# A change to a kernel

A Trainium2 kernel in raw Bass. Each change is traced through the code before it is run; then its result is given, and at the end why.

## The inputs

From the reference program:

~~~python
D_MODEL = 1024
BATCH = 1
SEQ = 512
DEPTH = 2
DEC_BATCH = 8
DEC_SEQ = 8
PAST_LEN = 4096
PAGE_SIZE = 128
CONV_WIDTH = 512
CONV_K = 3
RET_HEADS = 4
RET_DK = 128
RET_DV = 256
RET_QK_WIDTH = RET_HEADS * RET_DK
RET_V_WIDTH = RET_HEADS * RET_DV
RET_CHUNK = 128
MEM_LEN = 256
MEM_HEADS = 4
MEM_HEAD_DIM = 128
MEM_WIDTH = MEM_HEADS * MEM_HEAD_DIM
N_BRANCH = 3
D_FF = 4 * D_MODEL
ROPE_BASE = 10000.0
LN_EPS = 1e-5
GN_EPS = 1e-6
DEEPNORM_ALPHA = (2 * DEPTH) ** 0.25
DEEPNORM_BETA = (8 * DEPTH) ** -0.25
SPLITS = (CONV_WIDTH, CONV_WIDTH, CONV_WIDTH, RET_QK_WIDTH, RET_QK_WIDTH,
          RET_V_WIDTH, RET_V_WIDTH, MEM_WIDTH, N_BRANCH * D_MODEL)
IN_WIDTH = sum(SPLITS)
kernel_name = "hybrid_conv_retention_memory_deepnorm_step"
_drawn_inputs = setup_inputs
def setup_inputs(seed: int = 0) -> dict:
    key = jax.random.key(seed)
    ks = jax.random.split(key, 24)
    f32 = jnp.float32
    nrm = lambda k, shape, scale: jax.random.normal(k, shape, f32) * scale
    return {
        "x_prompt": nrm(ks[0], (BATCH, SEQ, D_MODEL), 1.0),
        "x_sample": nrm(ks[1], (DEC_BATCH, DEC_SEQ, D_MODEL), 1.0),
        "cache_mem_k": nrm(ks[2], (DEPTH, DEC_BATCH, MEM_LEN, MEM_HEADS, MEM_HEAD_DIM), 1.0),
        "cache_mem_v": nrm(ks[3], (DEPTH, DEC_BATCH, MEM_LEN, MEM_HEADS, MEM_HEAD_DIM), 1.0),
        "state_conv": nrm(ks[4], (DEPTH, DEC_BATCH, CONV_K - 1, CONV_WIDTH), 1.0),
        "state_ret": nrm(ks[5], (DEPTH, DEC_BATCH, RET_HEADS, RET_DK, RET_DV), RET_DK ** -0.5),
        "mem_prompt": nrm(ks[6], (BATCH, MEM_LEN, D_MODEL), 1.0),
        "w_in": nrm(ks[7], (DEPTH, D_MODEL, IN_WIDTH), D_MODEL ** -0.5),
        "b_gate": nrm(ks[8], (DEPTH, N_BRANCH * D_MODEL), 0.02),
        "conv_w": nrm(ks[9], (DEPTH, CONV_K, CONV_WIDTH), CONV_K ** -0.5),
        "ret_gn_g": 1.0 + nrm(ks[10], (DEPTH, RET_V_WIDTH), 0.02),
        "w_conv_out": nrm(ks[11], (DEPTH, CONV_WIDTH, D_MODEL), CONV_WIDTH ** -0.5),
        "w_ret_out": nrm(ks[12], (DEPTH, RET_V_WIDTH, D_MODEL), RET_V_WIDTH ** -0.5),
        "w_mem_out": nrm(ks[13], (DEPTH, MEM_WIDTH, D_MODEL), MEM_WIDTH ** -0.5),
        "w_out": nrm(ks[14], (DEPTH, D_MODEL, D_MODEL), DEEPNORM_BETA * D_MODEL ** -0.5),
        "w_mem_kv": nrm(ks[15], (DEPTH, D_MODEL, 2 * MEM_WIDTH), D_MODEL ** -0.5),
        "ln1_g": 1.0 + nrm(ks[16], (DEPTH, D_MODEL), 0.02),
        "ln1_b": nrm(ks[17], (DEPTH, D_MODEL), 0.02),
        "w_up": nrm(ks[18], (DEPTH, D_MODEL, D_FF), D_MODEL ** -0.5),
        "w_down": nrm(ks[19], (DEPTH, D_FF, D_MODEL), DEEPNORM_BETA * D_FF ** -0.5),
        "ln2_g": 1.0 + nrm(ks[20], (DEPTH, D_MODEL), 0.02),
        "ln2_b": nrm(ks[21], (DEPTH, D_MODEL), 0.02),
    }
def setup_inputs(seed=0):
    import zlib
    import numpy as np
    out = dict(_drawn_inputs(seed))
    spreads = {}
    factors = {'b_gate': 8.0, 'ret_gn_g': 8.0}
    for name, (base, spread) in spreads.items():
        noise = np.random.default_rng([zlib.crc32(name.encode()), seed]).standard_normal(out[name].shape)
        drawn = base * np.exp(spread * noise) if base else spread * noise
        out[name] = __import__('jax').numpy.asarray(drawn.astype(out[name].dtype))
    for name, factor in factors.items():
        out[name] = (out[name] * factor).astype(out[name].dtype)
    return out
~~~

## The kernel

This version passes the check below. Parts that the changes do not touch are left out, as marked.

~~~python
import numpy as np
import concourse.bass as bass
from concourse import mybir
F32 = mybir.dt.float32
F32R = mybir.dt.float32r
ALU = mybir.AluOpType
ACT = mybir.ActivationFunctionType
AX = mybir.AxisListType
DEPTH = 2
D = 1024
SEQ, NB, TS = 512, 8, 8
NS = NB * TS
N = NS + SEQ
HALF = N // 2
P = 128
KT = D // P
# ... lines 17 to 19 left out
ALPHA = (2 * DEPTH) ** 0.25
LN_EPS, GN_EPS = 1e-5, 1e-6
ATT_SCALE = P ** -0.5
RET_SCALE = DK ** -0.5
LOG_G = [float(np.log1p(-np.exp2(-5.0 - h))) for h in range(H)]
G_CHUNK = [float(np.exp(CHUNK * g)) for g in LOG_G]
G_TS = [float(np.exp(TS * g)) for g in LOG_G]
PAD = NB * (TS + 2) + SEQ + 2
C_CB, C_CC, C_CH, C_RQ, C_MQ, C_GATE = 0, 512, 1024, 1536, 4608, 5120
T_RQK, T_RV, T_RG, T_RO, T_KV, T_MQ, T_CC, T_CH, T_CB = 0, 8, 16, 24, 40, 48, 52, 56, 60
T_AM, T_WO, T_FF, TILES = 64, 96, 104, 168
STATE_RING = 6
GRP = NB // 2
# ... lines 33 to 38 stand in the diff
K_SIN = K_COS + N
K_DMP = K_SIN + N
K_DMS = K_DMP + H * P
K_QDP = K_DMS + H * NS
K_QDS = K_QDP + H * P
K_KDP = K_QDS + H * NS
K_KDS = K_KDP + H
K_ID = K_KDS + H * GRP
K_MEAN = K_ID + P
K_ALL = K_MEAN + P
# ... lines 49 to 72 left out
def layers(nc, xT, memT, kT_cache, v_cache, conv_state, ret_state, w_in, w_conv_out, w_ret_out,
           w_mem_out, w_out, w_mem_kv, w_up, w_down, vectors, table,
# ... lines 75 to 83 left out
    stage = place("stage", [P, 2, KT, 2 * P], F32)
    w_hi = place("w_hi", [P, RING, PIECE], F32R)
    w_lo = place("w_lo", [P, RING, PIECE], F32R)
# ... lines 87 to 93 left out
    rot4 = place("rot4", [P, 4, 2, HALF], F32, a_bhi)
# ... lines 95 to 102 left out
    S = place("S", [P, H, DV], F32, a_r + 8192)
# ... lines 104 to 140 left out
    relu4 = c_at("relu4", [P, 4, HALF], F32, 0)
    y = c_at("y", [P, KT, N], F32, 2 * N)
    shift = c_at("shift", [P, N], F32, 9728)
    racc, dacc, sqacc, var = (place(n, [P, N], F32, a_g + 4 * N * i)
                              for i, n in enumerate(("racc", "dacc", "sqacc", "var")))
    sq = place("sq", [P, 2, N], F32, a_g + 20 * N)
    table_sb = place("table_sb", [P, K_ALL], F32)
# ... lines 148 to 163 left out
    ident = table_sb[:, K_ID:K_ID + P]
    per_d = table_sb[:, K_MEAN:K_MEAN + P]
    def const3(first, a, b, p=P):
        return table_sb[0:p, first:first + a * b].rearrange("p (a b) -> p a b", a=a)
# ... lines 168 to 177 left out
    qb = nc.alloc_psum_tensor("qb", [P, 4, 512], F32)
    def pair(par):
        return gp[:, 2 * par:2 * par + 2, 0:HALF]
    COLS = (slice(0, HALF), slice(HALF, N))
    def halves(ap):
        return ap.rearrange("p (a b) -> p a b", a=2)
    sem = nc.alloc_semaphore
    split_done = sem("split_done")
    tile_done = sem("tile_done")
    pair_free = [sem(f"pair_free{i}") for i in range(2)]
    stage_full = [sem(f"stage_full{i}") for i in range(2)]
    hi_done = sem("hi_done")
    split_begun = sem("split_begun")
    side_full = [sem(f"side_full{i}") for i in range(4)]
# ... lines 192 to 198 stand in the diff
    oT_ready = sem("oT_ready")
    kv_full = [sem(f"kv_full{i}") for i in range(KV_RING)]
    kv_used = sem("kv_used")
    x_ready = [sem(f"x_ready{h}") for h in range(2)]
    half_done = sem("half_done")
    rot_a, rot_a_done = sem("rot_a"), sem("rot_a_done")
    relu_a, hidden_a = sem("relu_a"), sem("hidden_a")
    added_a = sem("added_a")
# ... lines 207 to 243 left out
    block_cm = nc.Block()
    block = block_cm.__enter__()
    @block.sync
    def _(sp):
        def load(l, t, half, src):
            sp.wait_ge(split_done, l * TILES + t + 2)
            rows = src.shape[0] * src.shape[1] // P
            sp.dma_start(stage[:, half, 0:rows, :], src.rearrange("l (k p) c -> p (l k) c", p=P)).then_inc(stage_full[half], 16)
# ... lines 252 to 259 stand in the diff
                four(l, j * 8 + T_RO + 4, w_ret_out, j * 512)
            with sp.Fori(0, 2) as j:
                four(l, j * 4 + T_KV, w_mem_kv, j * 512)
            four(l, T_MQ, w_in, C_MQ)
            four(l, T_CC, w_in, C_CC)
            with sp.Fori(0, 2) as j:
                four(l, j * 4 + T_CH, w_in, j * (C_CB - C_CH) + C_CH)
            for br, w in ((0, w_conv_out), (1, w_mem_out)):
                with sp.Fori(0, 4) as j:
                    load(l, j * 4 + T_AM + 16 * br, 0,
                         w_in[bass.ds(l, 1), :, bass.ds(j * 2 * P + C_GATE + 2 * D * br, 2 * P)])
                    load(l, j * 4 + T_AM + 16 * br + 2, 1, w[bass.ds(l, 1), :, bass.ds(j * 2 * P, 2 * P)])
            with sp.Fori(0, 2) as j:
                four(l, j * 4 + T_WO, w_out, j * 512)
            with sp.Fori(0, 4) as g:
                with sp.Fori(0, 2) as j:
                    four(l, g * 16 + j * 4 + T_FF, w_up, g * D + j * 512)
                with sp.Fori(0, 2) as j:
                    four(l, g * 16 + j * 4 + T_FF + 8, w_down, j * 512, bass.ds(g * D, D))
        for h in range(2):
            for k in range(KT):
                sp.wait_ge(y_ready[h], k + 1)
                sp.dma_start(yT[k * P:(k + 1) * P, COLS[h]], y[:, k, COLS[h]]).then_inc(y_out, 16)
        sp.wait_ge(y_out, 32 * KT)
        sp.wait_ge(km_out, 32 * DEPTH)
        sp.wait_ge(st_out, 16 * DEPTH)
        sp.wait_ge(tail_out, 16 * DEPTH)
        for i in range(STATE_RING):
            sp.wait_ge(s_out_done[i], 16 * state_loads(i) * DEPTH)
    @block.gpsimd
    def _(pool):
        pool.sem_inc(split_done, RING)
        def split_four(l, first, rows=(KT, KT)):
            n = l * TILES + first
            for s in range(RING):
                pool.wait_ge(tile_done, n + s + 1)
                if s % 2 == 0:
                    pool.wait_ge(stage_full[s // 2], l * (TILES * 4) + first * 4 + 16)
                pool.sem_inc(split_begun, 1)
                nk = rows[s // 2]
                raw = stage[:, s // 2, 0:nk, (s % 2) * P:(s % 2 + 1) * P]
                hi, lo = (w[:, s, 0:nk * P].rearrange("p (k c) -> p k c", k=nk) for w in (w_hi, w_lo))
                nc.gpsimd.tensor_scalar(hi, raw, 1.0, 1.0, ALU.mult, ALU.mult).then_inc(hi_done, 1)
                pool.wait_ge(hi_done, n + s + 1)
                for k in range(0, nk, 2):
                    ins = nc.gpsimd.tensor_tensor(lo[:, k:k + 2, :], raw[:, k:k + 2, :],
                                                  hi[:, k:k + 2, :].bitcast(F32), ALU.subtract)
                ins.then_inc(split_done, 1)
        def layer(l, last):
            with pool.Fori(0, T_AM // RING - 1) as it:
                split_four(l, it * RING + RING)
            with pool.Fori(0, (T_WO - T_AM) // RING) as it:
# ... lines 312 to 321 stand in the diff
        pe.sem_inc(tile_done, RING)
        def product(l, t, half_t, i, hi, lo, nk=KT, wait_k=None, within=None):
            pe.wait_ge(split_done, l * TILES + t + 1 + RING)
            pe.wait_ge(pair_free[i % 2], l * (TILES // 2) + half_t + 1)
            n, last = 0, None
            for k in range(nk):
                if wait_k is not None:
                    wait_k(k)
                for w, x in ((w_hi, hi), (w_hi, lo), (w_lo, hi)):
                    for half in range(2):
                        last = mm(gp[:, 2 * (i % 2) + half, 0:HALF], w[:, i % 4, k * P:(k + 1) * P],
# ... lines 333 to 337 left out
        def half_product(l, t, part):
            i = t % 2
            if part == 0:
                pe.wait_ge(split_done, l * TILES + t + 1 + RING)
                pe.wait_ge(pair_free[i], l * (TILES // 2) + t // 2 + 1)
            for k in range(part * KT // 2, (part + 1) * KT // 2):
                for n, (w, x) in enumerate(((w_hi, x_hi), (w_hi, x_lo), (w_lo, x_hi))):
                    for half in range(2):
                        last = mm(gp[:, 2 * i + half, 0:HALF], w[:, t % 4, k * P:(k + 1) * P],
                                  x[:, k, half * HALF:(half + 1) * HALF], start=(k == n == 0),
                                  stop=(k == KT - 1 and n == 2))
            if part == 1:
                last.then_inc(tile_done, 1)
        def half_rows(j, half, hi, lo, ks):
            for k in ks:
                for n, (w, x) in enumerate(((w_hi, hi), (w_hi, lo), (w_lo, hi))):
                    last = mm(gp[:, j, 0:HALF], w[:, j, k * P:(k + 1) * P], x(k, half), start=(k == n == 0),
                              stop=(k == KT - 1 and n == 2))
            return last
        def may_start_a(l, t, j):
# ... lines 358 to 363 stand in the diff
                pe.wait_ge(x_ready[0], x_count(l, t) + k + 1)
                for j in range(2):
                    last = half_rows(j, 0, *X, [k])
                    if k == KT - 1:
                        last.then_inc(half_done, 1)
                if k == KT // 2 - 1:
                    ks_between()
            for j in (2, 3):
                may_start_a(l, t, j)
                half_rows(j, 0, *X, range(KT)).then_inc(half_done, 1)
        def four_b(l, t, bank_free):
            for j in range(2):
                pe.wait_ge(bank_free, l * 4 + j + 1)
            for k in range(KT):
                pe.wait_ge(x_ready[1], x_count(l, t) + k + 1)
                for j in range(2):
                    last = half_rows(j, 1, *X, [k])
                    if k == KT - 1:
                        last.then_inc(tile_done, 1)
            for j in (2, 3):
                pe.wait_ge(bank_free, l * 4 + j + 1)
                half_rows(j, 1, *X, range(KT)).then_inc(tile_done, 1)
        def x_count(l, t):
            return l * 16 + (8 if t >= T_FF else 0)
        def closing_four(l, t, x, hi, lo):
            for j in range(4):
                may_start_a(l, t, j)
                half_rows(j, 0, hi, lo, range(KT)).then_inc(half_done, 1)
            for j in range(4):
                pe.wait_ge(added_a, l * 8 + 4 * x + j + 1)
                last = half_rows(j, 1, hi, lo, range(KT // 2))
                if j == 0:
                    norm_stats(l, x, 0)
                last = half_rows(j, 1, hi, lo, range(KT // 2, KT))
                last.then_inc(tile_done, 1)
        def tiles_of(buf, first=None):
            def get(k, half):
                if first is None:
                    return buf[:, k, half * HALF:(half + 1) * HALF]
                return buf[:, bass.ds(first + k, 1), half * HALF:(half + 1) * HALF].rearrange("p a b -> p (a b)")
            return get
        X = (tiles_of(x_hi), tiles_of(x_lo))
# ... lines 406 to 411 left out
        def average(bank, rows, start=True, stop=True):
            last = f32(qb[:, bank, 0:HALF], per_d, rows, start=start, stop=stop)
            if stop:
                last.then_inc(side_full[bank], 1)
        def norm_shift(l, x):
            pe.wait_ge(shift_sum, l * 2 + x + 1)
            for h in range(2):
                take(l, h, ("shift", x))
                average(h, racc[:, COLS[h]])
        def norm_stats(l, x, h):
            n, cols = l * 2 + x, COLS[h]
# ... lines 423 to 430 left out
            else:
                pe.wait_ge(pair_free[1], l * (TILES // 2) + (T_FF, TILES)[x] // 2 + 1)
# ... lines 433 to 439 left out
        for l in range(DEPTH):
            four_a(l, T_RQK, ks_between=lambda: norm_stats(l - 1, 1, 1) if l else None)
            four_b(l, T_RQK, rot_a)
            for i in range(4, 8):
                product(l, T_RQK + i, (T_RQK + i) // 2, i, *X)
            with pe.Fori(0, 2) as j:
                for i in (0, 2):
                    pe.wait_ge(split_done, l * TILES + j * 4 + T_RV + i + 2 + RING)
                    for t in (1, 2, 3, 4, 0):
                        first = 0 if t == 0 else NS + (t - 1) * P
                        if t == 1:
                            pe.wait_ge(pair_free[0], l * (TILES // 2) + j * 2 + (T_RV + i) // 2 + 1)
                        elif t == 0:
                            pe.wait_ge(pair_free[1], l * (TILES // 2) + j * 2 + (T_RV + i) // 2 + 1)
# ... lines 454 to 530 left out
            def sample_states(step, hp):
# ... lines 532 to 536 left out
                for h in (2 * hp, 2 * hp + 1):
                    for g in range(2):
                        rows = slice(g * GT, (g + 1) * GT)
# ... lines 540 to 549 left out
            pe.wait_ge(table_in, 16)
# ... lines 551 to 610 left out
            for i in range(4):
                t = T_KV + i
                pe.wait_ge(split_done, l * TILES + t + 1 + RING)
                pe.wait_ge(pair_free[i % 2], l * (TILES // 2) + t // 2 + 1)
# ... lines 615 to 621 left out
            for i in (0, 2):
                t = T_KV + 4 + i
                pe.wait_ge(split_done, l * TILES + t + 2 + RING)
                for m in range(2):
                    pe.wait_ge(pair_free[m], l * (TILES // 2) + t // 2 + 1)
# ... lines 627 to 756 left out
            def mlp(g, first=False, last=False):
# ... lines 758 to 760 left out
                for i in range(4 * first, 8):
                    product(l, g * 16 + T_FF + i, g * 8 + (T_FF + i) // 2, i, *X)
# ... lines 763 to 765 left out
                            within=(lambda: norm_shift(l, 1)) if last and i == SHIFT_TILES else None)
                if last:
                    closing_four(l, TILES - 4, 1, *B)
            mlp(0, first=True)
            with pe.Fori(1, 3) as g:
                mlp(g)
            mlp(3, last=True)
            if l == DEPTH - 1:
                norm_stats(l, 1, 1)
# ... lines 775 to 784 stand in the diff
            tile_is_done(act, l, t)
            ins = act_fn(halves(gate[:, i, :]), pair(i % 2), ACT.Sigmoid, bias=vcol(V_BG + br * KT + tile))
            free_pair(ins, i)
        for l in range(DEPTH):
            def turn(l, j, src, dst):
                act_fn(dst[:, 0], src(slice(0, P)), ACT.Copy)
                act_fn(dst[0:64, 1], src(slice(64, P)), ACT.Copy)
                return act_fn(dst[64:P, 1], src(slice(0, 64)), ACT.Copy)
            def rot_first_half(l, j):
                act.wait_ge(half_done, l * 16 + j + 1)
                act.wait_ge(rot_done, l * 8 + 2)
                turn(l, j, lambda p: gp[p, j, 0:HALF], rot4[:, j]).then_inc(rot_a, 1)
# ... lines 797 to 799 left out
            act.wait_ge(x_ready[1], l * 16 + 8)
# ... lines 801 to 803 left out
            for j in range(4):
                tile_is_done(act, l, T_RQK + j)
                act.wait_ge(rot_a_done, l * 4 + j + 1)
                turn(l, j, lambda p: gp[p, j, 0:HALF], rot4[:, j]).then_inc(rot_in, 1)
                act.wait_ge(rot_in, l * 8 + j + 1)
                act.sem_inc(pair_free[j // 2], 1)
            for i in range(4, 8):
                tile_is_done(act, l, T_RQK + i)
                act.wait_ge(rot_done, l * 8 + i + 1)
                turn(l, i, lambda p: gp[p, 2 * (i % 2):2 * (i % 2) + 2, 0:HALF],
                     rot[:, i % 2].rearrange("p c (a b) -> p c a b", a=2)).then_inc(rot_in, 1)
                act.wait_ge(rot_in, l * 8 + i + 1)
                act.sem_inc(pair_free[i % 2], 1)
# ... lines 817 to 822 left out
            for i in range(4):
                cols = slice(i * 2 * P, (i + 1) * 2 * P)
                act.wait_ge(values_done, l * 4 + i + 1)
                act_fn(v[:, 1:5, cols], gp[:, 0:2, :].rearrange("p a (b c) -> p (a b) c", b=2), ACT.Copy).then_inc(v_ready, 1)
                act.wait_ge(v_ready, l * 8 + 2 * i + 1)
                act.sem_inc(pair_free[0], 1)
                tile_is_done(act, l, T_RV + 2 * i + 1)
                act_fn(v[:, 0, cols], gp[:, 2, 0:2 * P], ACT.Copy).then_inc(v_ready, 1)
                act.wait_ge(v_ready, l * 8 + 2 * i + 2)
                act.sem_inc(pair_free[1], 1)
            def sigmoid(i):
                tile_is_done(act, l, T_RG + i)
                if i >= 2:
                    act.wait_ge(pair_free[i % 2], l * (TILES // 2) + (T_RG + i - 2) // 2 + 2)
                act_fn(halves(tmp[:, i % 2, :]), pair(i % 2), ACT.Sigmoid).then_inc(sig_in, 1)
            def root(c, n):
                act.wait_ge(var_in, l * 5 + c + 1)
                act_fn(sd[:, 0:n], ve[:, 0:n], ACT.Sqrt).then_inc(std_in, 1)
            act.wait_ge(vec_in, l * 16 + 16)
            act.wait_ge(rot_done, l * 8 + 8 + 2)
            def turned(c):
                for bank in (2, 3):
                    filled(act, l, bank, ("ot", c))
                    act_fn(oT[:, 4 * (bank - 2):4 * (bank - 1), NS + c * P:NS + (c + 1) * P],
                           qb[:, bank, :].rearrange("p (a b) -> p a b", a=4), ACT.Copy).then_inc(oT_ready, 1)
                    act.wait_ge(oT_ready, l * 8 + 2 * c + bank - 1)
                    act.sem_inc(side_free[bank], 1)
# ... lines 850 to 895 left out
            for i in range(4):
                if i == 0:
                    act.wait_ge(pair_free[1], l * (TILES // 2) + (T_RO + 7) // 2 + 2)
                gate_tile(l, T_RO + 8 + i, i, 1, 4 + i)
            for i in range(4):
                tile_is_done(act, l, T_KV + i)
                act_fn(km[:, i, :], gp[:, 2 * (i % 2), 0:ML], ACT.Copy).then_inc(km_ready, 1)
                act.wait_ge(km_ready, l * 8 + i + 1)
                act.sem_inc(pair_free[i % 2], 1)
            for i in (0, 2):
                tile_is_done(act, l, T_KV + 5 + i)
                for m in range(2):
                    act_fn(vm[:, m, i * P:(i + 2) * P], gp[:, 2 * m, 0:2 * P], ACT.Copy).then_inc(km_ready, 1)
                    act.wait_ge(km_ready, l * 8 + 4 + i + m + 1)
                    act.sem_inc(pair_free[m], 1)
            act.dma_start(kT_new[bass.ds(l, 1), :, :, :].rearrange("l p h m -> (l p) h m"), km[:, :, :]).then_inc(km_out, 16)
            act.dma_start(v_new[bass.ds(l, 1), :, :].rearrange("l (m p) c -> p (l m) c", p=P), vm[:, :, :]).then_inc(km_out, 16)
            for t0, buf, s in ((T_MQ, mq, mq_ready), (T_CC, cc, cc_in)):
                for i in range(4):
                    tile_is_done(act, l, t0 + i)
                    act_fn(halves(buf[:, i, :]), pair(i % 2), ACT.Copy).then_inc(s, 1)
                    act.wait_ge(s, l * 4 + i + 1)
                    act.sem_inc(pair_free[i % 2], 1)
# ... lines 919 to 921 left out
            def cache_in(i):
                src = (kT_cache[bass.ds(l, 1), i, :, :].rearrange("l p c -> (l p) c") if i < NB else
                       v_cache[bass.ds(l, 1), i - NB, :, :].rearrange("l (m p) c -> p (l m) c", p=P))
                dst = kv_slot(i) if i < NB else kv_slot(i).rearrange("p (m c) -> p m c", m=2)
                act.dma_start(dst, src).then_inc(kv_full[i % KV_RING], 16)
# ... lines 927 to 935 left out
            def conv_gate(n):
                t = T_AM + 4 * (n // 2) + n % 2
                if n >= 4:
                    act.wait_ge(pair_free[n % 2], l * (TILES // 2) + (t - 8 + 2) // 2 + 2)
# ... lines 940 to 950 left out
            def transposed(h):
                b0 = 2 * (h % 2)
                for m in range(2):
# ... lines 954 to 956 left out
                    act_fn(pT[:, m, :], qb[:, b0 + m, :], ACT.Copy).then_inc(side_free[b0 + m], 1)
# ... lines 958 to 977 left out
            for g in range(2):
                ins = act_fn(pr_s[:, g, :], qb[:, 3, g * ML:(g + 1) * ML], ACT.Exp, bias=nb[:, 0, g:g + 1],
                             scale=ATT_SCALE, accum_out=rs[:, 0, g:g + 1])
# ... lines 981 to 986 left out
            act_fn(ov[:, :], qb[:, 1, 0:2 * P], ACT.Copy).then_inc(side_free[1], 1)
# ... lines 988 to 991 left out
            for m in range(KT):
                if m == 0:
                    act.wait_ge(m_ready, l * 8 + 8)
                act_fn(r[:, m, :], x_hi[:, m, :].bitcast(F32), ACT.Copy, scale=ALPHA).then_inc(scaled_in, 1)
            def norm(x, start_next):
                n = l * 2 + x
                last = l == DEPTH - 1 and x == 1
# ... lines 999 to 1001 left out
                act_fn(halves(shift[:, :]), qb[:, 0:2, 0:HALF], ACT.Copy, scale=KT / SHIFT_TILES).then_inc(shift_in, 1)
                act.wait_ge(shift_in, n + 1)
                for bank in (0, 1):
                    act.sem_inc(side_free[bank], 1)
                for k in range(4):
# ... lines 1007 to 1009 left out
                    act_fn(sq[:, k % 2, :], r[:, k, :], ACT.Square).then_inc(sq_ready, 1)
                def square(h, k):
                    if h == 0:
                        act.wait_ge(added_a, n * 4 + k - 4 + 1)
                    else:
                        act.wait_ge(pair_free[(k - 4) // 2],
# ... lines 1016 to 1020 left out
                    act_fn(sq[:, k % 2, COLS[h]], r[:, k, COLS[h]], ACT.Square).then_inc(half_sq[h], 1)
                def mean_square(h):
                    filled(act, l, h, ("mean", x))
                    act_fn(shift[:, COLS[h]], qb[:, h, 0:HALF], ACT.Square).then_inc(mean_sq_in, 1)
                def root_of(h):
                    act.wait_ge(lvar_in, n * 2 + h + 1)
                    act_fn(var[:, COLS[h]], var[:, COLS[h]], ACT.Sqrt).then_inc(lstd_in, 1)
                def high(h, k):
                    act.wait_ge(y1_ready[h], n * 8 + k + 1)
                    if last:
                        act_fn(y[:, k, COLS[h]], r[:, k, COLS[h]], ACT.Identity, bias=vcol(b + k)).then_inc(y_ready[h], 1)
                    else:
                        act_fn(x_hi[:, k, COLS[h]], r[:, k, COLS[h]], ACT.Identity, bias=vcol(b + k)).then_inc(xh_in[h], 1)
                for k in range(4, 7):
                    square(0, k)
                act_fn(warm[:, :], per_d[:, 0:1], ACT.Sqrt)
                square(0, 7)
                mean_square(0)
                root_of(0)
                square(1, 4)
                high(0, 0)
                square(1, 5)
                high(0, 1)
                square(1, 6)
# ... lines 1045 to 1054 stand in the diff
                    high(1, k)
                start_next(2)
                for k in range(3, 5):
                    high(1, k)
                start_next(3)
                for k in range(5, KT):
                    high(1, k)
            def relu_first_half(j):
                act.wait_ge(half_done, l * 16 + 8 + j + 1)
                act.wait_ge(hid_ready, l * 32 + 2)
                act_fn(relu4[:, j, :], gp[:, j, 0:HALF], ACT.Relu).then_inc(relu_a, 1)
            act_fn(lb1_scaled[:, :], vec[:, V_LB1:V_LB1 + KT], ACT.Copy, scale=ALPHA).then_inc(lb1_in, 1)
            norm(0, relu_first_half)
            def residual(k):
                if k == 0:
                    act.wait_ge(lb1_in, l + 1)
                for h in range(2):
                    act.wait_ge(x_ready[h], l * 16 + 8 + k + 1)
                act_fn(r[:, k, :], r[:, k, :], ACT.Identity, bias=lb1_scaled[:, k:k + 1], scale=ALPHA).then_inc(r_ready, 1)
            def relu_tile(g, i):
                tile_is_done(act, l, g * 16 + T_FF + i)
                act.wait_ge(hid_ready, l * 32 + g * 8 + i + 1)
                act_fn(halves(relu[:, i % 2, :]), pair(i % 2), ACT.Relu).then_inc(relu_in, 1)
                act.wait_ge(relu_in, l * 32 + g * 8 + i + 1)
                act.sem_inc(pair_free[i % 2], 1)
            for j in range(4):
                tile_is_done(act, l, T_FF + j)
                act.wait_ge(hidden_a, l * 4 + j + 1)
                act_fn(relu4[:, j, :], gp[:, j, 0:HALF], ACT.Relu).then_inc(relu_in, 1)
                act.wait_ge(relu_in, l * 32 + j + 1)
                act.sem_inc(pair_free[j // 2], 1)
# ... lines 1086 to 1089 left out
            with act.Fori(1, 4) as g:
                for i in range(8):
                    relu_tile(g, i)
            norm(1, (lambda j: rot_first_half(l + 1, j)) if l < DEPTH - 1 else (lambda j: None))
    @block.vector
    def _(dve):
# ... lines 1096 to 1100 left out
            dve.wait_ge(dve_step, steps[0])
        def split(hi, lo, x):
            link(vec_.tensor_copy(hi, x))
            return vec_.tensor_tensor(lo, x, hi.bitcast(F32), ALU.subtract)
        for i in range(2):
            dve.sem_inc(pair_free[i], 1)
        for i in range(4):
            dve.sem_inc(side_free[i], 1)
        dve.sem_inc(rot_done, 2)
# ... lines 1110 to 1118 stand in the diff
            dve.sem_clear(dve_step)
            steps[0] = 0
            def rotate(dst, pair_of, cols):
                link(vec_.tensor_tensor(pair_of[:, 0], pair_of[:, 0], table_sb[:, K_COS + cols.start:K_COS + cols.stop],
                                        ALU.mult))
                link(vec_.tensor_tensor(pair_of[:, 1], pair_of[:, 1], table_sb[:, K_SIN + cols.start:K_SIN + cols.stop],
                                        ALU.mult))
                return vec_.tensor_tensor(dst[:, cols], pair_of[:, 0], pair_of[:, 1], ALU.add)
            for j in range(4):
                dve.wait_ge(rot_a, l * 4 + j + 1)
                rotate(qT[:, j], rot4[:, j], COLS[0]).then_inc(rot_a_done, 1)
            for j in range(4):
                dve.wait_ge(rot_in, l * 8 + j + 1)
                rotate(qT[:, j], rot4[:, j], COLS[1]).then_inc(rot_done, 1)
            for i in range(4, 8):
                dve.wait_ge(rot_in, l * 8 + i + 1)
                rotate(kT[:, i - 4], rot[:, i % 2], slice(0, N)).then_inc(rot_done, 1)
            def swish(i):
                dve.wait_ge(sig_in, l * 8 + i + 1)
                vec_.scalar_tensor_tensor(halves(sil[:, i, :]), pair(i % 2), vcol(V_GN + i), halves(tmp[:, i % 2, :]),
                                          ALU.mult, ALU.mult).then_inc(pair_free[i % 2], 1)
# ... lines 1140 to 1150 left out
            def group_norm(c, groups):
# ... lines 1152 to 1154 left out
                for h in range(groups):
                    ins = vec_.tensor_scalar(on[:, h, :], qb[:, 2 + h // 2, (h % 2) * DV:(h % 2 + 1) * DV],
                                             mv[:, h, 0:1], rstd[:, h:h + 1], ALU.subtract, ALU.mult)
                    if h % 2:
                        ins.then_inc(side_free[2 + h // 2], 1)
            def decays(c):
                cols = slice(NS + c * P, NS + (c + 1) * P)
                link(vec_.tensor_tensor(qd[:, :, :], qT[:, :, cols], const3(K_QDP, H, P), ALU.mult))
                filled(dve, l, 0, ("sc", c))
                vec_.tensor_tensor(sc[:, :, :], qb[:, 0, :].rearrange("p (a b) -> p a b", a=H),
                                   const3(K_DMP, H, P), ALU.mult).then_inc(side_free[0], 1)
# ... lines 1166 to 1176 left out
            def gated(k):
# ... lines 1178 to 1182 left out
                vec_.tensor_tensor(b_lo[:, k, NS:N], t, b_hi[:, k, NS:N].bitcast(F32), ALU.subtract).then_inc(b_ready, 1)
            def masked_queries():
                link(vec_.memset(q_of[:, :, :, :], 0.0))
                for b in range(NB):
                    cols, own = slice(b * TS, (b + 1) * TS), slice(b % GRP * TS, (b % GRP + 1) * TS)
# ... lines 1188 to 1201 left out
                vec_.tensor_tensor(dst[0:NS, :].rearrange("p (a b) -> p a b", a=H), keys.rearrange("p (a b) -> p a b", a=H),
                                   const3(K_KDS + step * H, H, 1, NS).to_broadcast([NS, H, P]), ALU.mult).then_inc(knb_ready, 1)
            def new_state(step, hp):
                for g in range(2):
                    filled(dve, l, g, ("kvs", 2 * step + hp))
                    for h in (2 * hp, 2 * hp + 1):
                        s = s_in(2 * step + g)[:, h, :]
                        ins = vec_.scalar_tensor_tensor(s, s, G_TS[h], qb[:, g, (h % 2) * DV:(h % 2 + 1) * DV],
                                                        ALU.mult, ALU.add)
# ... lines 1211 to 1216 stand in the diff
            group_norm(0, H)
            decays(1)
            swish(0)
            swish(1)
            spread(1, H)
            state(1)
            group_norm(1, H)
            decays(2)
# ... lines 1225 to 1263 left out
            for g in range(2):
                cols = slice(g * GT, (g + 1) * GT)
# ... lines 1266 to 1275 left out
            for j in range(2):
                for i in range(4):
                    tile_is_done(dve, l, T_RO + 8 * j + 4 + i)
                    vec_.tensor_tensor(halves(r[:, 4 * j + i, :]), pair(i % 2), halves(gate[:, i, :]),
                                       ALU.mult).then_inc(pair_free[i % 2], 1)
            dve.wait_ge(hist_in, l * 16 + 16)
            for i in range(4):
# ... lines 1283 to 1293 left out
                link(vec_.tensor_tensor(upr[:, 2:2 + HALF - NS], gp[:, b0, NS:HALF], c3[:, NS:HALF], ALU.mult))
                vec_.tensor_tensor(upr[:, 2 + HALF - NS:2 + SEQ], gp[:, b0 + 1, 0:HALF], c3[:, HALF:N],
                                   ALU.mult).then_inc(pair_free[i % 2], 1)
                dve.wait_ge(pair_free[i % 2], l * (TILES // 2) + (T_CH + i) // 2 + 2)
                link(vec_.tensor_copy(tail[:, i, 0:2 * NB].rearrange("p (b t) -> p b t", b=NB), us[:, :, TS:TS + 2]))
                link(vec_.tensor_copy(tail[:, i, 2 * NB:2 * NB + 2], upr[:, SEQ:SEQ + 2]))
                for w in range(3):
                    wc = vcol(V_CONV + 4 * w + i)
                    for dst, src in ((c3[:, 0:NS].rearrange("p (b t) -> p b t", b=NB), us[:, :, w:w + TS]),
                                     (c3[:, NS:N], upr[:, w:w + SEQ])):
                        if w == 0:
                            ins = vec_.tensor_scalar(dst, src, wc, None, ALU.mult)
                        else:
                            ins = vec_.scalar_tensor_tensor(dst, src, wc, dst, ALU.mult, ALU.add)
                    link(ins)
            for i in range(4):
                tile_is_done(dve, l, T_CB + i)
                vec_.tensor_tensor(halves(cc[:, i, :]), pair(i % 2), halves(cc[:, i, :]), ALU.mult).then_inc(pair_free[i % 2], 1)
                dve.wait_ge(pair_free[i % 2], l * (TILES // 2) + (T_CB + i) // 2 + 2)
                split(b_hi[:, i, :], b_lo[:, i, :], cc[:, i, :]).then_inc(z_ready, 1)
            def maxima(n, view, rows):
                link(vec_.reduce_max(mx[:, n % 2, 0:rows], view, axis=AX.X))
                vec_.tensor_scalar(nb[:, n % 2, 0:rows], mx[:, n % 2, 0:rows], -ATT_SCALE, None, ALU.mult).then_inc(nb_ready, 1)
# ... lines 1317 to 1331 left out
            def head_out(h):
# ... lines 1333 to 1335 left out
                vec_.tensor_tensor(b_lo[:, 4 + h, NS:N], qb[:, b0, :], b_hi[:, 4 + h, NS:N].bitcast(F32),
                                   ALU.subtract).then_inc(side_free[b0], 1)
            def branch_out(br, n):
                t, m, i = T_AM + 16 * br + 4 * (n // 2) + 2 + n % 2, n, n % 4
                tile_is_done(dve, l, t)
                vec_.tensor_tensor(halves(tmp[:, i % 2, :]), pair(i % 2), halves(gate[:, i, :]),
                                   ALU.mult).then_inc(pair_free[i % 2], 1)
                dve.wait_ge(pair_free[i % 2], l * (TILES // 2) + t // 2 + 2)
# ... lines 1344 to 1387 left out
            vec_.tensor_tensor(o_lo, o4, o_hi.bitcast(F32), ALU.subtract).then_inc(side_free[0], 1)
            for n in range(KT):
                branch_out(1, n)
            def norm(x, ahead):
# ... lines 1392 to 1395 left out
                def add(m):
                    tile_is_done(dve, l, t0 + m)
                    vec_.tensor_tensor(halves(r[:, m, :]), halves(r[:, m, :]), pair(m % 2),
                                       ALU.add).then_inc(pair_free[m % 2], 1)
                    dve.wait_ge(pair_free[m % 2], l * (TILES // 2) + (t0 + m) // 2 + 2)
# ... lines 1401 to 1409 left out
                def add_half(h, k):
                    j = k - 4
                    half = vec_.tensor_tensor
                    if h == 0:
                        dve.wait_ge(half_done, l * 16 + 4 + 8 * x + j + 1)
                        half(r[:, k, COLS[0]], r[:, k, COLS[0]], gp[:, j, 0:HALF], ALU.add).then_inc(added_a, 1)
                        dve.wait_ge(added_a, n * 4 + j + 1)
                    else:
                        tile_is_done(dve, l, t0 + k)
                        half(r[:, k, COLS[1]], r[:, k, COLS[1]], gp[:, j, 0:HALF], ALU.add).then_inc(pair_free[j // 2], 1)
                        dve.wait_ge(pair_free[j // 2], l * (TILES // 2) + (t0 + 4) // 2 + 1 + j % 2 + 1)
# ... lines 1421 to 1426 left out
                def half_square(h, k):
                    dve.wait_ge(half_sq[h], n * 4 + k - 4 + 1)
                    vec_.tensor_tensor(sqacc[:, COLS[h]], sqacc[:, COLS[h]], sq[:, k % 2, COLS[h]],
                                       ALU.add).then_inc(half_sq_added[h], 1)
                    dve.wait_ge(half_sq_added[h], n * 3 + k - 4 + 1)
                def variance(h):
                    dve.wait_ge(mean_sq_in, n * 2 + h + 1)
                    filled(dve, l, 2 + h, ("sq", x))
                    vec_.scalar_tensor_tensor(var[:, COLS[h]], qb[:, 2 + h, 0:HALF], LN_EPS, shift[:, COLS[h]],
                                              ALU.add, ALU.subtract).then_inc(lvar_in, 1)
                def inverse(h):
                    dve.wait_ge(lstd_in, n * 2 + h + 1)
                    link(vec_.reciprocal(qb[:, 2 + h, 0:HALF], var[:, COLS[h]]))
                def centre(h, k):
                    link(vec_.tensor_tensor(r[:, k, COLS[h]], r[:, k, COLS[h]], qb[:, h, 0:HALF], ALU.subtract))
                def scale(h, k):
                    vec_.scalar_tensor_tensor(r[:, k, COLS[h]], r[:, k, COLS[h]], vcol(g + k), qb[:, 2 + h, 0:HALF],
                                              ALU.mult, ALU.mult).then_inc(y1_ready[h], 1)
                def low(h, k):
                    if not last:
                        dve.wait_ge(xh_in[h], n * 8 + k + 1)
                        vec_.scalar_tensor_tensor(x_lo[:, k, COLS[h]], r[:, k, COLS[h]], vcol(b + k),
                                                  x_hi[:, k, COLS[h]].bitcast(F32), ALU.add,
                                                  ALU.subtract).then_inc(x_ready[h], 1)
                def normal(h, k):
                    if k + 1 < KT:
                        centre(h, k + 1)
                    scale(h, k)
                    if k:
                        low(h, k - 1)
                def finished(h):
                    low(h, KT - 1)
                    dve.wait_ge(y1_ready[h], n * 8 + 8)
                    for bank in (h, 2 + h):
                        dve.sem_inc(side_free[bank], 1)
# ... lines 1462 to 1467 left out
                vec_.tensor_tensor(racc[:, :], r[:, 0, :], r[:, 1, :], ALU.add).then_inc(shift_sum, 1)
# ... lines 1469 to 1474 left out
                link(vec_.scalar_tensor_tensor(dacc[:, :], shift[:, :], -float(SHIFT_TILES), racc[:, :], ALU.mult, ALU.add))
# ... lines 1476 to 1478 left out
                dve.sem_inc(d_ready, 1)
# ... lines 1480 to 1484 left out
                dve.sem_inc(d_ready, 1)
# ... lines 1486 to 1500 left out
                variance(0)
                add_half(1, 4)
                half_sums(1, 4)
                inverse(0)
                centre(0, 0)
                normal(0, 0)
                add_half(1, 5)
                half_square(1, 4)
                half_sums(1, 5)
                normal(0, 1)
                add_half(1, 6)
                half_square(1, 5)
                half_sums(1, 6)
                normal(0, 2)
# ... lines 1515 to 1520 stand in the diff
                variance(1)
                inverse(1)
                centre(1, 0)
                for k in range(KT):
                    normal(1, k)
                finished(1)
            def merged_ahead(m):
                dve.wait_ge(scaled_in, l * 8 + m + 1)
# ... lines 1529 to 1531 left out
            def group(g, first_step, first=False, last=False):
# ... lines 1533 to 1537 left out
                def hidden(i, t, cols):
                    glink(vec_.tensor_tensor(t, t, t, ALU.mult))
                    glink(vec_.tensor_copy(b_hi[:, i, cols], t))
                    return vec_.tensor_tensor(b_lo[:, i, cols], t, b_hi[:, i, cols].bitcast(F32), ALU.subtract)
                if first:
                    for j in range(4):
                        dve.wait_ge(relu_a, l * 4 + j + 1)
                        hidden(j, relu4[:, j, :], COLS[0]).then_inc(hidden_a, 1)
                    for j in range(4):
                        dve.wait_ge(relu_in, l * 32 + j + 1)
                        hidden(j, relu4[:, j, :], COLS[1]).then_inc(hid_ready, 1)
                for i in range(4 * first, 8):
                    dve.wait_ge(relu_in, l * 32 + g * 8 + i + 1)
                    hidden(i, relu[:, i % 2, :], slice(0, N)).then_inc(hid_ready, 1)
                if first:
                    dve.wait_ge(r_ready, l * 8 + 8)
                if not last:
                    for m in range(KT):
                        tile_is_done(dve, l, g * 16 + T_FF + 8 + m)
                        vec_.tensor_tensor(halves(r[:, m, :]), halves(r[:, m, :]), pair(m % 2),
                                           ALU.add).then_inc(pair_free[m % 2], 1)
                return n[0]
            base = steps[0] + group(0, steps[0], first=True)
            with dve.Fori(1, 3) as g:
# ... lines 1562 to 1566 left out
            if l < DEPTH - 1:
                for h in range(2):
                    dve.wait_ge(x_ready[h], l * 16 + 24)
# ... lines 1570 to 1574 left out
def shape_table():
    t = np.zeros((P, K_ALL), np.float32)
# ... lines 1577 to 1584 left out
    t[:, K_DMP:K_DMP + H * P] = keep.reshape(P, -1)
# ... lines 1586 to 1597 left out
def kernel(**inputs):
# ... lines 1599 to 1602 left out
    def columns(x):
        return x.reshape(DEPTH, -1, P).transpose(0, 2, 1)
    ins = {
        "xT": c(np.concatenate([a["x_sample"].reshape(NS, D), a["x_prompt"].reshape(SEQ, D)]).T),
        "memT": c(a["mem_prompt"].reshape(ML, D).T),
        "kT_cache": c(a["cache_mem_k"].transpose(0, 1, 4, 3, 2).reshape(DEPTH, NB, P, H * ML)),
        "v_cache": c(a["cache_mem_v"].reshape(DEPTH, NB, ML, CW)),
        "conv_state": c(a["state_conv"].reshape(DEPTH, NB, 2, 4, P).transpose(0, 4, 3, 1, 2).reshape(DEPTH, P, 64)),
# ... lines 1611 to 1613 left out
        ins[w] = c(a[w])
# ... lines 1615 to 1633 left out
~~~

## The check

Each version is built for the chip and then run in the instruction-level simulator with its race detector on. The run must end, and the outputs must be finite and agree with the reference within bounds. A version can fail by a data race, a semaphore race, a deadlock, NaN or inf, wrong values, a read of memory that it has not written, or a refusal by the build. The simulator fills memory that was never written with NaN and refuses most reads of bytes that still belong to an earlier tile.

## Change 1, to the kernel above

~~~diff
--- before.py
+++ after.py
@@ -33,6 +33,7 @@
 GT = GRP * TS
 KV_RING = 5
 SHIFT_TILES = 2
+LAST_BY_POOL = 3
 RING = 4
 PIECE = KT * P
 K_COS = 0
@@ -192,7 +193,11 @@
     side_free = [sem(f"side_free{i}") for i in range(4)]
     dve_step = sem("dve_step")
     table_in, vec_in, hist_in, mem_in = (sem(n) for n in ("table_in", "vec_in", "hist_in", "mem_in"))
-    x_in = [[sem(f"x_in{h}_{k}") for k in range(KT)] for h in range(2)]
+    x_in = [[sem(f"x_in{h}_{p}") for p in range(KT // 2)] for h in range(2)]
+    rope_in = sem("rope_in")
+    first_in = [sem(f"first_in{q}") for q in range(KT)]
+    first_hi, first_split = sem("first_hi"), sem("first_split")
+    last_mean_in, last_centred = sem("last_mean_in"), sem("last_centred")
     s_in_full = [sem(f"s_in_full{i}") for i in range(STATE_RING)]
     s_out_done = [sem(f"s_out_done{i}") for i in range(STATE_RING)]
     values_done = sem("values_done")
@@ -252,8 +257,21 @@
         def four(l, t, w, col, rows=slice(0, D)):
             for i in range(2):
                 load(l, t + 2 * i, i, w[bass.ds(l, 1), rows, bass.ds(col + i * 2 * P, 2 * P)])
-        with sp.Fori(0, DEPTH) as l:
-            with sp.Fori(0, 6) as j:
+        def x_pair(h, p):
+            rows = slice(2 * p * P, (2 * p + 2) * P)
+            return dict(out=r[:, 2 * p:2 * p + 2, COLS[h]], in_=xT[rows, COLS[h]].rearrange("(k p) c -> p k c", p=P))
+        for q in range(KT):
+            rows = slice(q % 4 * 2 * P, (q % 4 + 1) * 2 * P)
+            src = w_in[0:1, rows, C_RQ + q // 4 * 2 * P:C_RQ + (q // 4 + 1) * 2 * P]
+            sp.dma_start(stage[:, q // 4, q % 4 * 2:q % 4 * 2 + 2, :],
+                         src.rearrange("l (k p) c -> p (l k) c", p=P)).then_inc(first_in[q], 16)
+        for p in range(KT // 2):
+            sp.dma_start(**x_pair(1, p)).then_inc(x_in[1][p], 16)
+        sp.dma_start(table_sb[:, 0:K_DMP], table[:, 0:K_DMP]).then_inc(rope_in, 16)
+        four(0, 4 + T_RQK, w_in, 512 + C_RQ)
+        sp.dma_start(table_sb[:, K_DMP:K_ALL], table[:, K_DMP:K_ALL]).then_inc(table_in, 16)
+        for l in range(DEPTH):
+            with sp.Fori(2 if l == 0 else 0, 6) as j:
                 four(l, j * 4 + T_RQK, w_in, j * 512 + C_RQ)
             with sp.Fori(0, 2) as j:
                 four(l, j * 8 + T_RO, w_in, j * 512 + C_GATE + D)
@@ -312,10 +330,25 @@
                 split_four(l, it * RING + T_AM, rows=(KT, KT // 2))
             with pool.Fori(0, (TILES - T_WO) // RING + 1 - last) as it:
                 split_four(l, it * RING + T_WO)
-        split_four(0, 0)
+        for q in range(KT):
+            pool.wait_ge(first_hi, q + 1)
+            for k in (q % 4 * 2, q % 4 * 2 + 1):
+                hi, lo = (w[:, q // 4 * 2:q // 4 * 2 + 2, k * P:(k + 1) * P] for w in (w_hi, w_lo))
+                ins = nc.gpsimd.tensor_tensor(lo, stage[:, q // 4, k, :].rearrange("p (s c) -> p s c", s=2),
+                                              hi.bitcast(F32), ALU.subtract)
+            ins.then_inc(first_split, 1)
+            if q % 4 == 3:
+                pool.wait_ge(first_split, q + 1)
+                pool.sem_inc(stage_full[q // 4], 16)
+                pool.sem_inc(hi_done, 2)
+                pool.sem_inc(split_done, 2)
         with pool.Fori(0, DEPTH - 1) as l:
             layer(l, False)
         layer(DEPTH - 1, True)
+        pool.wait_ge(last_mean_in, 1)
+        for k in range(LAST_BY_POOL, KT):
+            nc.gpsimd.tensor_tensor(r[:, k, COLS[1]], r[:, k, COLS[1]], racc[:, COLS[1]],
+                                    ALU.subtract).then_inc(last_centred, 1)
     @block.tensor
     def _(pe):
         mm = nc.tensor.matmul
@@ -358,6 +391,17 @@
             pe.wait_ge(split_done, l * TILES + t + j + 1 + RING)
             pe.wait_ge(pair_free[j // 2], l * (TILES // 2) + t // 2 + 1)
         def four_a(l, t, ks_between):
+            if l == 0 and t == T_RQK:
+                for two in range(2):
+                    pe.wait_ge(pair_free[two], 1)
+                    for k in range(KT):
+                        pe.wait_ge(first_split, 4 * two + k // 2 + 1)
+                        pe.wait_ge(x_ready[0], k + 1)
+                        for j in (2 * two, 2 * two + 1):
+                            last = half_rows(j, 0, *X, [k])
+                            if k == KT - 1:
+                                last.then_inc(half_done, 1)
+                return
             for j in range(2):
                 may_start_a(l, t, j)
             for k in range(KT):
@@ -775,10 +819,16 @@
     @block.scalar
     def _(act):
         act_fn = nc.scalar.activation
-        for h in range(2):
-            for k in range(KT):
-                act.dma_start(r[:, k, COLS[h]], xT[k * P:(k + 1) * P, COLS[h]]).then_inc(x_in[h][k], 16)
-        act.dma_start(table_sb[:, :], table).then_inc(table_in, 16)
+        for p in range(KT // 2):
+            rows = slice(2 * p * P, (2 * p + 2) * P)
+            act.dma_start(r[:, 2 * p:2 * p + 2, COLS[0]],
+                          xT[rows, COLS[0]].rearrange("(k p) c -> p k c", p=P)).then_inc(x_in[0][p], 16)
+        for q in range(KT):
+            act.wait_ge(first_in[q], 16)
+            hi = w_hi[:, q // 4 * 2:q // 4 * 2 + 2, q % 4 * 2 * P:(q % 4 + 1) * 2 * P]
+            act_fn(hi.rearrange("p s (k c) -> p k s c", k=2),
+                   stage[:, q // 4, q % 4 * 2:q % 4 * 2 + 2, :].rearrange("p k (s c) -> p k s c", s=2),
+                   ACT.Copy).then_inc(first_hi, 1)
         def free_pair(ins, i):
             ins.then_inc(pair_free[i % 2], 1)
         def gate_tile(l, t, i, br, tile):
@@ -1045,10 +1095,15 @@
                 high(0, 2)
                 high(0, 3)
                 square(1, 7)
-                for k in range(4, KT):
+                for k in range(4, 6 if last else KT):
                     high(0, k)
                 mean_square(1)
+                if last:
+                    act_fn(racc[:, COLS[1]], qb[:, 1, 0:HALF], ACT.Copy).then_inc(last_mean_in, 1)
                 root_of(1)
+                if last:
+                    high(0, 6)
+                    high(0, 7)
                 start_next(0)
                 start_next(1)
                 for k in range(3):
@@ -1110,9 +1165,10 @@
         dve.sem_inc(hid_ready, 2)
         for h in range(2):
             for k in range(KT):
-                dve.wait_ge(x_in[h][k], 16)
+                if k % 2 == 0:
+                    dve.wait_ge(x_in[h][k // 2], 16)
                 split(x_hi[:, k, COLS[h]], x_lo[:, k, COLS[h]], r[:, k, COLS[h]]).then_inc(x_ready[h], 1)
-        dve.wait_ge(table_in, 16)
+        dve.wait_ge(rope_in, 16)
         for h in range(2):
             dve.wait_ge(x_ready[h], 8)
         for l in range(DEPTH):
@@ -1211,6 +1267,7 @@
                     ins.then_inc(side_free[g], 1)
             link(vec_.memset(S[:, :, :], 0.0))
             dve.wait_ge(rot_done, l * 8 + 8 + 2)
+            dve.wait_ge(table_in, 16)
             decays(0)
             spread(0, H)
             state(0)
@@ -1515,6 +1572,20 @@
                 half_square(1, 6)
                 normal(0, 3)
                 add_half(1, 7)
+                if last:
+                    normal(0, 4)
+                    normal(0, 5)
+                    variance(1)
+                    normal(0, 6)
+                    normal(0, 7)
+                    for k in range(LAST_BY_POOL):
+                        centre(1, k)
+                    inverse(1)
+                    for k in range(KT):
+                        if k >= LAST_BY_POOL:
+                            dve.wait_ge(last_centred, k - LAST_BY_POOL + 1)
+                        scale(1, k)
+                    return
                 for k in range(4, KT):
                     normal(0, k)
                 finished(0)
~~~

### Trace

1. Hunks in order.
   - `LAST_BY_POOL = 3` is new.
   - `x_in` becomes one semaphore per row pair. `rope_in`, `first_in`, `first_hi`, `first_split`, `last_mean_in` and `last_centred` are new.
   - Sync loads the first four weight tiles in eight DMAs, then the second half of x, the rope part of the table, tiles 4 to 7, and the rest of the table. Its layer loop becomes a Python loop.
   - Pool drops `split_four(0, 0)`, writes only `w_lo` for tiles 0 to 3, and at the end centres `r[:, 3:8, COLS[1]]`.
   - PE `four_a` gets a layer 0 branch.
   - ACT loads half of x and writes `w_hi` for tiles 0 to 3. In the last norm it copies bank 1 of `qb` to `racc`.
   - DVE waits `rope_in` early and `table_in` later, and the last norm gets its own tail.

2. First weight DMAs. For q=0, rows 0:256 and columns 1536:1792 go to `stage[:, 0, 0:2, :]`, shape [128, 2, 256]. For q=3, rows are 768:1024 and stage rows 6:8. For q=7, columns 1792:2048 go to half 1, rows 6:8. Every byte of `stage` is covered once, each DMA with its own semaphore at 16.

3. ACT split. For q=5, `hi` is `w_hi[:, 2:4, 256:512]`, viewed p k s c as [128, 2, 2, 128]. The stage view is [128, 2, 2, 128] in the same order. Slot 2 gets columns 0:128 of half 1, which is what the old `(s % 2) * P` gave. The operands are SBUF with three free dims, and ACT already writes F32R in `high`. `act.wait_ge(first_in[q], 16)` covers the read.

4. Pool low part. For q=5, k is 2 then 3: `w_lo[:, 2:4, 256:384]`, then 384:512, from `stage[:, 1, k, :]` as [128, 2, 128]. `first_hi >= 6` means ACT has finished q=5. Only the second instruction carries `first_split`; each core works on its own partitions and runs its queue in order, so the increment covers both.

5. Replacement counts. Does every count that the removed call raised come back?
   - `split_done` starts at 4. At q=3 it becomes 6, at q=7 it becomes 8. Sync's `load(0, 4, 0)` waits 6 and `load(0, 6, 1)` waits 8, so stage halves are overwritten only after ACT and Pool have read them.
   - `hi_done` reaches 4. The next `split_four` starts with n=4, and its first wait is 5, met by its own instruction.
   - `stage_full[0]` gets 16 from Pool, then 16 from the DMA, which is itself held behind the later `split_done`. The next wait is 4*4+16=32, which needs both. No alternative increment can meet it.
   - `tile_done >= 5` for slot 0 of the next four is met by the first tile of `four_b`, as before.
   - `split_begun` gets 4 fewer. No printed line waits on it; any waiter would be in left-out lines, so this stays an unclosed risk and not a finding.

6. PE branch. For two=0, k=0 it waits `first_split >= 1`; k=7 waits 4; for two=1, k=7 waits 8. These match q = 4*two + k//2. `pair_free[two] >= 1` equals the old wait at l=0, t=0. Each bank j takes start at k=0 and stop at k=7, and interleaved tiles are in different banks. `half_done` rises in order j=0..3. The skipped `ks_between` yields None at l=0. `four_b` reuses weights already waited for.

7. x loads. The pair DMA fills `r[:, 2p:2p+2, COLS[h]]`. DVE waits `x_in[h][k // 2]` at even k, and the odd k follows on the same engine. `S`, which shares space with `r`, is memset by DVE much later. Sync issues half 1 without waiting on anything, so no cycle arises.

8. Table. K_COS and K_SIN lie below K_DMP, so `rope_in` covers `rotate`. `decays(0)` reads K_QDP after the new `table_in` wait; PE has its own `pe.wait_ge(table_in, 16)`. Between them the printed DVE code reads the table only in `rotate`; lines 1140 to 1150 are left out. The second table DMA sits behind `split_done >= 8`, which depends only on DMAs, ACT and Pool, so it is issued.

9. Sync loop. Fori from 2 to 6 at l=0 starts with t=8, column C_RQ+1024, following t=0 and t=4 done by hand. Layer 1 keeps 0 to 6. `bass.ds(l, 1)` with an integer l is the form ACT uses.

10. Last norm, waits. ACT: `high(0, 4)`, `high(0, 5)`, `mean_square(1)`, copy, `root_of(1)`, `high(0, 6)`, `high(0, 7)`. DVE: `normal(0, 4)`, `normal(0, 5)`, then `variance(1)` waiting for `mean_sq_in`. `high(0, 5)` needs the sixth `y1_ready[0]`, given by `normal(0, 5)`. `root_of(1)` needs `variance(1)`. No cycle. The early `return` drops `finished`, whose `side_free` increments have no printed later taker in the last layer.

11. Pool centring. Pool waits `last_mean_in`, after the ACT copy and so after ACT's squares and after the PE average that `filled` awaits. That orders the earlier use of `r`. DVE takes k=0,1,2 and Pool 3..7; `scale(1, 3)` waits 1 and `scale(1, 7)` waits 5. DVE's remaining first-half work touches only COLS[0]. Is `racc` still in use when ACT overwrites it? Printed readers are `norm_shift` and the `dacc` line, both upstream of the mean average; the rest of `norm_stats` is left out. Both Pool operands are in SBUF, hence legal.

12. Bank 1 of `qb`. ACT increments `mean_sq_in` in `mean_square(1)`, then reads `qb[:, 1, 0:HALF]` again for `racc`. DVE passes `variance(1)` on that earlier increment, and `centre(1, 0)` reads bank 1 with no wait on `last_mean_in`. Is this a conflict? Both are reads, so no value depends on order; but the Trainium skill's PSUM page says two engines reading one bank and quadrant together do collide. In time, DVE first runs `variance(1)`, `centre(0, 7)`, `scale(0, 6)` and `scale(0, 7)`, about four instructions over 288 columns, while ACT needs only one copy that it can start at once. Overlap is therefore unlikely, though no semaphore excludes it. Bank 3, written by `inverse(1)`, is not read by ACT.

13. Weighing. Counts, shapes, waits and values agree wherever printed. The riskiest new access is the DVE read of bank 1 beside ACT's copy: a read against a read, kept apart by DVE's intervening work. Next is the missing `split_begun` count, whose waiters, if any, are not printed. The Pool writes of `r` are closed by `pool.wait_ge(last_mean_in, 1)` and `dve.wait_ge(last_centred, ...)`. The forecast is a pass, with an unordered bank access as the main alternative.

Verdict before the run: it passes the check (chance of passing: 63 in 100).

### Result

The version failed with a data race.

~~~text
PsumBankConflict: PSUM bank conflict (core 0): DVE READ(qb) and the earlier Activation READ(qb) both use PSUM bank 5, partitions 0-31, and nothing orders them: the earlier instruction is Activation instruction #586 and engine DVE is only synchronized with Activation instructions through #585.
Prior Instruction I-16665 : ACT Activation out=[dt.float32@racc_102_set+288:[[576, 128], [1, 288]]] in=[dt.float32@qb_set+512:[[2048, 128], [1, 288]], 0, 1, 0] func=ActivationFunctionType.Copy  update:S[last_mean_in]++1
Current Instruction I-19504 : DVE TensorTensor out=[dt.float32@r_60_set+288:[[4608, 128], [1, 288]]] in=[dt.float32@r_60_set+288:[[4608, 128], [1, 288]], dt.float32@qb_set+512:[[2048, 128], [1, 288]]] op=AluOpType.subtract  update:S[dve_step]++1
~~~

## Trying a fix

Step 12 found it: Activation instruction #586 is the `racc` copy, while DVE is synchronized only through #585, the `mean_sq_in` square. `centre(1, 0)` therefore reads PSUM bank 5 (`qb` bank 1) unordered. DVE needs `last_mean_in` before its three `centre(1, k)` reads.

~~~diff
--- before.py
+++ after.py
@@ -1579,4 +1579,5 @@
                     normal(0, 6)
                     normal(0, 7)
+                    dve.wait_ge(last_mean_in, 1)
                     for k in range(LAST_BY_POOL):
                         centre(1, k)
~~~

ACT's only increment of `last_mean_in` comes from the copy, so the count 1 means that the read of bank 1 is complete. The copy precedes `root_of(1)` and waits for nothing DVE does after `variance(1)`, so the wait closes no cycle. Pool's wait on the same semaphore is unaffected. The remaining risk is a later fault in the Pool centring, the tail scales or the dropped `finished`; their printed counts agree, so a pass is likely. Chance of passing: 88 in 100.

The patched version passed the check.

The pass confirms that with `dve.wait_ge(last_mean_in, 1)` the check finds nothing unordered on bank 1 of `qb`, and that it finds no later fault either; the patched version was not run on a chip. It cures the fault: the wait takes the copy's own increment. It gives up only the possible overlap of the copy with DVE's first centring. Pool's centring of `r[:, 3:8, COLS[1]]` stays, and no other printed place needs the same wait.

## Why change 1 failed

The deciding rule is in the Trainium skill's page "PSUM — Partial Sum Buffer": two engines may not use one bank and quadrant at the same time, reads against reads included. Before the change, ACT's last read of bank 1 was the square in `mean_square(1)`, so DVE's wait for `mean_sq_in` in `variance(1)` covered it.

On a chip the missing order is a real hazard: the same page reports an error and mostly wrong data for colliding reads. Whether the two would overlap in time there was not tested.

The trace in hindsight. Step 12 found the exact pair and then dismissed it: "Overlap is therefore unlikely, though no semaphore excludes it." A guess about duration stood in for an order. Step 13 repeated it as "kept apart by DVE's intervening work", which is false because that work does not wait for the copy, and forecast a pass. The second half of that sentence already decided the case. The printed code showed it: `last_mean_in` was waited on only by Pool, and DVE's first wait for `last_centred` comes at k=3, after `centre(1, 0)`. Step 12's "Both are reads, so no value depends on order" is also false on the chip, since colliding reads mostly return wrong data.

Step 4 took the untagged first Pool instruction as covered because each core runs in order. The check raised nothing there, and the patched version keeps that code. Step 6's remark on `ks_between` holds: at l=0 the function would do nothing, so not calling it loses nothing.

To carry over. When a change adds an access, even a read, to a PSUM bank after the instruction that signals another engine, check that the other engine's next access to the same bank and quadrant is ordered after the new one, by a wait on an increment that comes only once the new access is complete; a gap in expected time is not an order.
